# A change to a kernel

A Trainium2 kernel in Tile. Each change is traced through the code before it is run; then its result is given, and at the end why.

## The inputs

From the reference program:

~~~python
D_MODEL = 1024
BATCH = 1
SEQ = 1024
DEPTH = 1
HEAD_DIM = 64
D_MIX = D_MODEL
N_HEADS_A = (D_MIX // 2) // HEAD_DIM
N_KV_A = 2
N_HEADS_B = (D_MIX // 2) // HEAD_DIM
DILATED_CONFIGS = ((128, 1), (512, 4), (2048, 16))
Q_BLOCK = 128
GRID_W = 64
ROPE_THETA = 10000.0
D_FF = 2816
EPS = 1e-6
NEG_INF = -1e30
A_Q = N_HEADS_A * HEAD_DIM
A_KV = N_KV_A * HEAD_DIM
B_QKV = N_HEADS_B * HEAD_DIM
QKV_COLS = A_Q + 2 * A_KV + 3 * B_QKV
QKV_SPLITS = (A_Q, A_Q + A_KV, A_Q + 2 * A_KV, A_Q + 2 * A_KV + B_QKV, A_Q + 2 * A_KV + 2 * B_QKV)
kernel_name = "hybrid_gqa_axial_dilated_macaron_block"
_drawn_inputs = setup_inputs
def setup_inputs(seed: int = 0) -> dict:
    key = jax.random.key(seed)
    ks = jax.random.split(key, 18)
    f32 = jnp.float32
    def w(k, shape, fan_in):
        return jax.random.normal(k, shape, f32) * (fan_in ** -0.5)
    def gain(k, dim):
        return 1.0 + 0.02 * jax.random.normal(k, (DEPTH, dim), f32)
    return {
        "x": jax.random.normal(ks[0], (BATCH, SEQ, D_MODEL), f32),
        "ffn1_pre_g": gain(ks[1], D_MODEL),
        "ffn1_post_g": gain(ks[2], D_MODEL),
        "ffn1_w_gate": w(ks[3], (DEPTH, D_MODEL, D_FF), D_MODEL),
        "ffn1_w_up": w(ks[4], (DEPTH, D_MODEL, D_FF), D_MODEL),
        "ffn1_w_down": w(ks[5], (DEPTH, D_FF, D_MODEL), D_FF),
        "mix_pre_g": gain(ks[6], D_MODEL),
        "mix_post_g": gain(ks[7], D_MODEL),
        "w_qkv": w(ks[8], (DEPTH, D_MODEL, QKV_COLS), D_MODEL),
        "q_norm_g": gain(ks[9], HEAD_DIM),
        "k_norm_g": gain(ks[10], HEAD_DIM),
        "w_out": w(ks[11], (DEPTH, D_MIX, D_MODEL), D_MIX),
        "ffn2_pre_g": gain(ks[12], D_MODEL),
        "ffn2_post_g": gain(ks[13], D_MODEL),
        "ffn2_w_gate": w(ks[14], (DEPTH, D_MODEL, D_FF), D_MODEL),
        "ffn2_w_up": w(ks[15], (DEPTH, D_MODEL, D_FF), D_MODEL),
        "ffn2_w_down": w(ks[16], (DEPTH, D_FF, D_MODEL), D_FF),
    }
def setup_inputs(seed=0):
    import zlib
    import numpy as np
    out = dict(_drawn_inputs(seed))
    spreads = {}
    factors = {'ffn1_pre_g': 2.892,
     'ffn1_post_g': 4.391,
     'mix_post_g': 11.377,
     'q_norm_g': 8.0,
     'k_norm_g': 8.0,
     'ffn2_pre_g': 20.014,
     'ffn2_post_g': 34.048}
    for name, (base, spread) in spreads.items():
        noise = np.random.default_rng([zlib.crc32(name.encode()), seed]).standard_normal(out[name].shape)
        drawn = base * np.exp(spread * noise) if base else spread * noise
        out[name] = __import__('jax').numpy.asarray(drawn.astype(out[name].dtype))
    for name, factor in factors.items():
        out[name] = (out[name] * factor).astype(out[name].dtype)
    return out
~~~

## The kernel

This version passes the check below. Lines that stand in the diff are not repeated here, as marked.

~~~python
import os
from contextlib import ExitStack
import numpy as np
import concourse.bass as bass
import concourse.tile as tile
from concourse import mybir
from concourse.masks import make_identity
from concourse._compat import with_exitstack
F32 = mybir.dt.float32
FR = mybir.dt.float32r
I32 = mybir.dt.int32
AF = mybir.ActivationFunctionType
OP = mybir.AluOpType
AX = mybir.AxisListType
PSUM = bass.MemoryType.PSUM
DRAM = bass.MemoryType.DRAM
S = 1024
D = 1024
DFF = 2816
# ... lines 20 to 31 stand in the diff
    ov = out[0].rearrange("(h u c) d -> c h u d", h=2, c=4)
    def xrow(v, T):
        return v[T // 2, T % 2]
    def f32(ap):
        return ap.bitcast(F32)
    def open_pool(name, **kw):
        kw.setdefault("bufs", 1)
        return tc.alloc_tile_pool(name=name, reuse_waits="tile", **kw)
    const = ctx.enter_context(tc.tile_pool(name="const", bufs=1))
    stat = ctx.enter_context(tc.tile_pool(name="stat", bufs=4))
# ... lines 42 to 48 stand in the diff
    def load_bcast(t, g, scale=None):
        SP.dma_start(t, bass.AP(tensor=g.tensor, offset=g.offset, ap=[[0, 128], [1, g.shape[-1]]]))
        if scale is not None:
            POOL.tensor_scalar(t, t, scale, 1.0, op0=OP.mult, op1=OP.mult)
        return t
    def rstd(ss, n, inv, pool=None):
        a, b, y, t = [(pool or stat).tile([128, n], F32, name="rs_" + c, **({"bufs": 2} if pool else {}))
                      for c in "abyt"]
        DVE.tensor_scalar(a, ss, inv, EPS, op0=OP.mult, op1=OP.add)
        DVE.tensor_scalar(y.bitcast(I32), a.bitcast(I32), 1, None, op0=OP.arith_shift_right)
        DVE.tensor_scalar(b, a, -0.5, None, op0=OP.mult)
        DVE.tensor_scalar(y.bitcast(I32), y.bitcast(I32), -1.0, float(0x5f3759df), op0=OP.mult, op1=OP.add)
        for _ in range(3):
            if n == 1:
                DVE.scalar_tensor_tensor(t, y, b, y, op0=OP.mult, op1=OP.mult)
            else:
                DVE.tensor_tensor(t, y, y, op=OP.mult)
                DVE.tensor_tensor(t, t, b, op=OP.mult)
            DVE.scalar_tensor_tensor(y, t, 1.5, y, op0=OP.add, op1=OP.mult)
        return y
    def rms_scale(src, junk):
        ss = stat.tile([128, 1], F32, name="ss")
        ACT.activation(junk, src, AF.Square, accum_out=ss)
        return rstd(ss, 1, 1.0 / D)
    def rms_scale2(srcs, junks):
        sp = stat.tile([128, 2], F32, name="ss2")
        ss = stat.tile([128, 1], F32, name="ss")
        for n, (src, junk) in enumerate(zip(srcs, junks)):
            ACT.activation(junk, src, AF.Square, accum_out=sp[:, n:n + 1])
        DVE.tensor_tensor(ss, sp[:, 0:1], sp[:, 1:2], op=OP.add)
        return rstd(ss, 1, 1.0 / D)
    def to_actT(T, xn, ps):
        for h in range(2):
            p = ps.tile([128, 4, 128], F32, name="tp")
            for j in range(4):
                k = 4 * h + j
                PE.transpose(out=p[:, j, :], in_=xn[:, 128 * k:128 * k + 128], identity=ident)
            ACT.activation(actT[:, HI, T, 4 * h:4 * h + 4, :], p, AF.Copy)
            DVE.tensor_tensor(actT[:, LO, T, 4 * h:4 * h + 4, :], p, f32(actT[:, HI, T, 4 * h:4 * h + 4, :]),
                              op=OP.subtract)
    def split(hi, lo, raw, eng=POOL):
        ACT.activation(hi, raw, AF.Copy)
        eng.tensor_tensor(lo, raw, f32(hi), op=OP.subtract)
    class Ffn:
        def __init__(self, wg, wu, wd, tag):
            self.wg, self.wu, self.wd, self.tag = wg[0], wu[0], wd[0], tag
            self.W, self.RAW, self.Dn, self.H = {}, {}, {}, {}
            self.last = None
        def open_gu(self):
            self.gu = open_pool("gu" + self.tag, bufs=3, side="right")
        def open_dn(self):
            self.dn = open_pool("dn" + self.tag, bufs=3)
        def open_raw(self, side):
            self.side = side
            self.raw = open_pool("raw" + self.tag, bufs=2, side=side)
        def load_gu(self, g, c=0, n=256):
            for s, w in ((0, self.wg), (1, self.wu)):
                if c == 0:
                    self.RAW[s, g] = self.raw.tile([128, 8, 256], F32, name="rawgu")
                SP.dma_start(self.RAW[s, g][:, :, c:c + n],
                             w[:, 256 * g + c:256 * g + c + n].rearrange("(k p) f -> p k f", p=128))
        def split_gu(self, i):
            for s in range(2):
                w = self.gu.tile([128, 2, 8, 128], FR, name="wgu")
                split(w[:, HI], w[:, LO], self.RAW[s, i // 2][:, :, 128 * (i % 2):128 * (i % 2) + 128])
                self.W[s, i] = w
        def load_dn(self, i):
            r = self.dn.tile([128, D], F32, name="rawdn", bufs=2)
            SP.dma_start(r, self.wd[128 * i:128 * i + 128, :])
            w = (self.last or self.dn).tile([128, 2, D], FR, name="wdn")
            split(w[:, HI], w[:, LO], r)
            self.Dn[i] = w
        def gu_mm(self, i, ps):
            h = (self.last or self.dn).tile([128, 2, NT, 128], FR, name="h")
            self.H[i] = h
            P = {}
            order = [(0, 0, 4), (0, 4, 4), (1, 0, 4), (1, 4, 4)]
            if i == 0:
                order = [(0, 0, 2), (1, 0, 2), (0, 2, 2), (1, 2, 2), (0, 4, 4), (1, 4, 4)]
            for s, t0, nt in order:
                half = t0 // 4
                if (s, half) not in P:
                    P[s, half] = ps.tile([128, 4, 128], F32, name=f"p{s}{half}")
                p = P[s, half]
                w = self.W[s, i]
                n = 0
                for k in range(8):
                    for a, b in PASSES:
                        PE.matmul(p[:, t0 % 4:t0 % 4 + nt, :], w[:, a, k, :], actT[:, b, t0:t0 + nt, k, :],
                                  start=(n == 0), stop=(n == 23))
                        n += 1
                if s == 1 and (t0 + nt) % 4 == 0:
                    sg = self.dn.tile([128, 4, 128], F32, name="sg", bufs=2)
                    ACT.activation(sg, P[0, half], AF.Silu)
                    DVE.tensor_tensor(sg, sg, P[1, half], op=OP.mult)
                    hv = h[:, HI, 4 * half:4 * half + 4, :]
                    ACT.activation(hv, sg, AF.Copy)
                    DVE.tensor_tensor(h[:, LO, 4 * half:4 * half + 4, :], sg, f32(hv), op=OP.subtract)
        def dn_mm(self, chunks, T, y, ps):
            for dh in range(2):
                p = ps.tile([128, 512], F32, name="pd")
                n = 0
                for i in chunks:
                    for a, b in PASSES:
                        PE.matmul(p, self.H[i][:, a, T, :], self.Dn[i][:, b, 512 * dh:512 * dh + 512],
                                  start=(n == 0), stop=(n == 3 * len(chunks) - 1))
                        n += 1
                yv = y[:, T, 512 * dh:512 * dh + 512]
                if chunks[0] == 0:
                    ACT.activation(yv, p, AF.Copy)
                else:
                    DVE.tensor_tensor(yv, yv, p, op=OP.add)
        def run(self, y, psg, psd):
            for i in range(NF):
                g = i // 2
                if i % 2 == 0 and g + 1 < NF // 2:
                    self.load_gu(g + 1)
                if i + 1 < NF:
                    self.split_gu(i + 1)
                if i == NF - 1:
                    self.raw.release()
                    self.last = open_pool("last" + self.tag, side=self.side)
                if i > 0:
                    self.load_dn(i)
                self.gu_mm(i, psg)
                if i % 2 == 0 and 2 <= i < NF - 2:
                    for T in range(NT):
                        self.dn_mm((i - 2, i - 1), T, y, psd)
        def tail(self, T, y, psd):
            self.dn_mm(tuple(range(NF - 4, NF)), T, y, psd)
    f1 = Ffn(f1_g, f1_u, f1_d, "1")
    ypool = open_pool("y1", side="right")
    y = ypool.tile([128, NT, D], F32, name="y")
    f1.open_gu()
    gp = open_pool("gains1")
    f1.open_dn()
    f1.open_raw("left")
    with tc.tile_pool(name="id0", bufs=1) as idp:
        id0 = idp.tile([128, 128], F32, name="id0")
        make_identity(nc, id0)
        DVE.tensor_copy(identr, id0)
    for T in range(NT):
        SP.dma_start(y[:, T, :], xrow(xv, T))
        if T == 0:
            g_pre = load_bcast(gp.tile([128, D], F32, name="gB"), f1_pre)
        if T == 1:
            f1.load_gu(0, 0, 128)
    f1.load_gu(0, 128, 128)
    psd = open_pool("psd", bufs=2, space=PSUM)
    psg = open_pool("psg", space=PSUM)
    for T in range(NT):
        if T == 2:
            f1.split_gu(0)
        if T % 2 == 0:
            xn2 = f1.dn.tile([128, 2, D], F32, name="h")
        xn = xn2[:, T % 2, :]
        junk = f1.dn.tile([128, D], F32, name="rawdn", bufs=2)
        r = rms_scale(y[:, T, :], junk)
        if T % 2 == 0 or T < 2:
            DVE.scalar_tensor_tensor(xn, y[:, T, :], r, g_pre, op0=OP.mult, op1=OP.mult)
        else:
            ACT.activation(xn, y[:, T, :], AF.Copy, scale=r)
            POOL.tensor_tensor(xn, xn, g_pre, op=OP.mult)
        to_actT(T, xn, psd)
    f1.load_dn(0)
    f1.run(y, psg, psd)
    psg.release()
    f1.gu.release()
    COLS = [1792, 2048, 512, 0, 256, 768, 1024, 1280, 1536]
    WQ = {}
    def load_q_raw(j, pool):
        raw = pool.tile([128, 8, 256], F32, name="rawq")
        c = COLS[j]
        for kk in range(2):
            SP.dma_start(raw[:, 4 * kk:4 * kk + 4, :],
                         w_qkv[0][512 * kk:512 * kk + 512, c:c + 256].rearrange("(k p) f -> p k f", p=128))
        return raw
    def split_q(j, pool, raw):
        w = pool.tile([128, 2, 8, 256], FR, name="wq")
        WQ[j] = w
        for kk in range(2):
            split(w[:, HI, 4 * kk:4 * kk + 4, :], w[:, LO, 4 * kk:4 * kk + 4, :], raw[:, 4 * kk:4 * kk + 4, :])
    def qkv_mm(j, T, ps):
        p = ps.tile([128, 256], F32, name="pq", bufs=3)
        n = 0
        for k in range(8):
            for a, b in PASSES:
# ... lines 236 to 243 stand in the diff
    raw1 = load_q_raw(1, wq1)
    gm = []
    for n in range(2):
        t_ = f1.dn.tile([128, 512], F32, name="sg", bufs=2)
        gm.append(load_bcast(t_, mix_pre[:, 512 * n:512 * n + 512]))
    psq = open_pool("psq", space=PSUM)
    def halves(ap):
# ... lines 251 to 257 stand in the diff
            yt = y[:, T, :]
            r = rms_scale2(halves(yt), junk2(psq))
            xr = f1.dn.tile([128, D], F32, name="rawdn", bufs=2)
            SP.dma_start(xr, xrow(xv, T))
            DVE.scalar_tensor_tensor(yt, yt, r, g_post, op0=OP.mult, op1=OP.mult)
            POOL.tensor_tensor(yt, yt, xr, op=OP.add)
            SP.dma_start(x1d[T], yt)
        if 0 <= t - 1 < NT:
            T = t - 1
            yt = y[:, T, :]
            r = rms_scale2(halves(yt), junk2(psq))
            for yh, gh in zip(halves(yt), gm):
# ... lines 270 to 281 stand in the diff
    f1.dn.release()
    gp.release()
    wqm = open_pool("wqm", bufs=2)
    split_q(1, wqm, raw1)
    wq1.release()
    ypool.release()
    setA = [None, open_pool("setA1", side="right")]
    setA[0] = open_pool("setA0", side="right")
    tmp = open_pool("tmpq", bufs=2)
    psq = open_pool("psq2", bufs=2, space=PSUM)
    def rawq(j):
        return load_q_raw(j, RAWP)
    RAWP = open_pool("rawq")
    nxt = rawq(2)
    tabB = tmp.tile([128, NT, 2, 32], F32, name="tabB", bufs=1)
    SP.dma_start(tabB, rope_b)
    TAB = {}
    for nm, g, sc in (("k", kg, None), ("q", qg, 0.125)):
        gt = load_bcast(tmp.tile([128, HD], F32, name="gt"), g, sc)
        tv = tmp.tile([128, NT, 2, HD], F32, name="tab" + nm, bufs=1)
        SP.dma_start(tv, rope_a)
        cc, ss_ = tv[:, :, 0, :], tv[:, :, 1, :]
        POOL.tensor_tensor(cc, cc, gt[:, None, :].to_broadcast([128, NT, HD]), op=OP.mult)
        for hf in range(2):
            for rc in range(2):
                o = 32 * rc + 16 * hf
                s = 32 * rc + 16 * (1 - hf)
                POOL.tensor_tensor(ss_[:, :, o:o + 16], ss_[:, :, o:o + 16],
                                   gt[:, None, s:s + 16].to_broadcast([128, NT, 16]), op=OP.mult)
        TAB[nm] = (cc, ss_)
    SETA = []
    for g in range(2):
# ... lines 314 to 336 stand in the diff
        DVE.tensor_reduce(ss[:, T0:T0 + 4, :], jk.rearrange("p t (h f) -> p t h f", f=HD), axis=AX.X, op=OP.add)
    def a_rope(T, nm, ra, nh, rs):
        cc, ss_ = TAB[nm]
        xs = ra[:, T, 0:64 * nh].rearrange("p (h f) -> p h f", f=HD)
        t2 = tmp.tile([128, 256], F32, name="t2")[:, :64 * nh].rearrange("p (h f) -> p h f", f=HD)
        for hf in range(2):
            for rc in range(2):
                o = 32 * rc + 16 * hf
                s = 32 * rc + 16 * (1 - hf)
                POOL.tensor_tensor(t2[:, :, o:o + 16], xs[:, :, s:s + 16],
                                   ss_[:, T, None, o:o + 16].to_broadcast([128, nh, 16]), op=OP.mult)
        POOL.tensor_tensor(xs, xs, cc[:, T, None, :].to_broadcast([128, nh, HD]), op=OP.mult)
        DVE.tensor_tensor(xs, xs, t2, op=OP.add)
        DVE.tensor_tensor(xs, xs, rs[:, T, :, None].to_broadcast([128, nh, HD]), op=OP.mult)
        return xs
    def post_q(T, g, ra, rs):
        xo = a_rope(T, "q", ra, 4, rs)
        qs = tmp.tile([128, 4, 128], FR, name="qs")
        ACT.activation(qs[:, :, 0:64], xo, AF.Copy)
        DVE.tensor_tensor(qs[:, :, 64:128], xo, f32(qs[:, :, 0:64]), op=OP.subtract)
        p = psq.tile([128, 4, 128], F32, name="pt")
        for h in range(4):
            PE.transpose(out=p.bitcast(FR)[:, h, :], in_=qs[:, h, :], identity=identr)
        ACT.activation(SETA[g][0][:, :, 128 * T:128 * T + 128], p, AF.Copy)
    def post_k(T, ra, rs):
        xo = a_rope(T, "k", ra, 2, rs)
        ks = tmp.tile([128, 2, 2, 2, 64], FR, name="qs")
        xb = xo[:, :, None, :].to_broadcast([128, 2, 2, 64])
        ACT.activation(ks[:, :, 0], xb, AF.Copy)
        DVE.tensor_tensor(ks[:, :, 1], xb, f32(ks[:, :, 0]), op=OP.subtract)
        p = psq.tile([128, 4, 128], F32, name="pt")
        for h in range(2):
            for a in range(2):
                PE.transpose(out=p.bitcast(FR)[:, 2 * h + a, :],
                             in_=ks[:, h, a].rearrange("p d f -> p (d f)"), identity=identr)
        for g in range(2):
            DVE.tensor_copy(SETA[g][1][:, :, 128 * T:128 * T + 128], p[:, 2 * g:2 * g + 2, :])
    def post_v(ra):
        for g in range(2):
# ... lines 376 to 384 stand in the diff
        if 2 <= j <= 4:
            ra = tmp.tile([128, NT, 256], F32, name="ra")
            nh = 2 if j == 2 else 4
# ... lines 388 to 411 stand in the diff
    wqm.release()
    at = open_pool("attn", bufs=2)
    psA = open_pool("psA", bufs=2, space=PSUM)
    def col(ap, T):
        return ap[:, 128 * T:128 * T + 128]
    def normalize(P, w, l):
        il = stat.tile([128, 1], F32, name="il")
        DVE.reciprocal(il, l)
        POOL.tensor_scalar(P[:, 0:w], P[:, 0:w], il, 1.0, op0=OP.mult, op1=OP.mult)
    def scores_a(S, h, T):
        qT, kT, V = S
        sp = psA.tile([128, 1024], F32, name="sp")
        for half in range(2):
            for a in range(2):
                PE.matmul(sp[:, 512 * half:512 * half + 512], col(qT[:, h, :], T),
                          kT[:, a, 512 * half:512 * half + 512], start=(a == 0), stop=(a == 1))
        m = stat.tile([128, 1], F32, name="mx")
        l = stat.tile([128, 1], F32, name="lx")
        P = at.tile([128, 1024], F32, name="P", bufs=3)
        DVE.tensor_reduce(m, sp, axis=AX.X, op=OP.max, negate=True)
        ACT.activation(P, sp, AF.Exp, bias=m, scale=1.0, accum_out=l)
        normalize(P, 1024, l)
        return P
    def scores_b(S, T):
        qT, kT, V = S
        c, h = T // 2, T % 2
        sp = psA.tile([128, 1024], F32, name="sp")
        i0, i1 = 4 * (1 - h) + c, 8 + h
        q = qT[:, 4 * h + c, :]
        for a in range(2):
# ... lines 442 to 463 stand in the diff
            lv = pt[:, LO, b0:b0 + n, 128 * e:128 * e + 128]
            ACT.activation(hv, p[:, 0:n, :], AF.Copy)
            DVE.tensor_tensor(lv, p[:, 0:n, :], f32(hv), op=OP.subtract)
    def finish(o, head, Ts):
        b0 = 64 * (head % 2)
        t1 = at.tile([64, 256], F32, name="ot1")
        ACT.activation(t1, o[64:128, :], AF.Copy)
        t2 = at.tile([128, 256], F32, name="ot2")
        DVE.tensor_tensor(t2[b0:b0 + 64], o[0:64, :], t1, op=OP.add)
        tv = t2[b0:b0 + 64].rearrange("p (t f) -> p t f", t=2)
        hv = actT[b0:b0 + 64, HI, Ts, head // 2, :]
        lv = actT[b0:b0 + 64, LO, Ts, head // 2, :]
        POOL.tensor_scalar(hv, tv, 1.0, 1.0, op0=OP.mult, op1=OP.mult)
# ... lines 477 to 483 stand in the diff
                PE.matmul(o, V[:, k, :], pt[:, a, k, :], start=(n == 0), stop=(n == 15))
                n += 1
        finish(o, head, slice(T, T + 2))
# ... lines 487 to 493 stand in the diff
                PE.matmul(o, V[:, blk, :], pt[:, a, k, :], start=(n == 0), stop=(n == 9))
                n += 1
        for e in range(2):
            blk = 4 * (1 - h) + c + e
            for va, pa in PASSES:
                PE.matmul(o[0:64, 128 * e:128 * e + 128], V[:, blk, 64 * va:64 * va + 64],
                          pt[:, pa, 4, 128 * e:128 * e + 128], start=False, stop=(va == 1), skip_group_check=True)
# ... lines 501 to 546 stand in the diff
    for head in range(8, 16):
        UN += [(head, 2 * c + h, c % 2) for h in range(2) for c in range(4)]
    SB, PTt, PP = {}, {}, {}
    N = len(UN)
    y2 = None
    for i in range(N + 3):
        if i < N:
            head, T, e = UN[i]
            if head < 8:
                PP[i] = scores_a(SETA[head // 4], head % 4, T)
            else:
                PP[i] = scores_b(SB[head], T)
        if 0 <= i - 2 < N:
            head, T, e = UN[i - 2]
            if e == 0:
                PTt[i - 2] = at.tile([128, 2, 8, 256], FR, name="PT")
            transposes(PP.pop(i - 2), PTt[i - 2 - e], e, 8 if head < 8 else 6)
        if 0 <= i - 3 < N:
            head, T, e = UN[i - 3]
            if e == 1:
                if head < 8:
                    pv_a(SETA[head // 4], PTt.pop(i - 4), head, T - 1)
                else:
                    pv_b(SB[head], PTt.pop(i - 4), head, T - 2)
# ... lines 571 to 588 stand in the diff
    f2 = Ffn(f2_g, f2_u, f2_d, "2")
    f2.open_gu()
    f2.open_raw("right")
    gp = open_pool("gains2")
    wo = open_pool("wo")
    WO = []
    for c in range(8):
        w = wo.tile([128, 2, D], FR, name=f"wo{c}")
        split(w[:, HI], w[:, LO], y[:, c, :], POOL if c % 2 else DVE)
        WO.append(w)
    g_mo = load_bcast(y[:, 6, :], mix_post)
    g_pre = load_bcast(y[:, 7, :], f2_pre)
    f2.load_gu(0)
    pso = open_pool("pso", bufs=2, space=PSUM)
    ZT = {}
    for t in range(NT + 2):
        if t < NT:
            T = t
            xr = y[:, T % 2, :]
            SP.dma_start(xr, x1d[T])
            p = pso.tile([128, 1024], F32, name="pz")
            for dh in range(2):
                n = 0
                for c in range(8):
                    for a, b in PASSES:
                        PE.matmul(p[:, 512 * dh:512 * dh + 512], actT[:, a, T, c, :],
                                  WO[c][:, b, 512 * dh:512 * dh + 512], start=(n == 0), stop=(n == 23))
                        n += 1
            z = y[:, 2 + T % 4, :]
            ZT[T] = z
            r = rms_scale2(halves(p), junk2(pso))
            DVE.scalar_tensor_tensor(z, p, r, g_mo, op0=OP.mult, op1=OP.mult)
            POOL.tensor_tensor(z, z, xr, op=OP.add)
            SP.dma_start(x2d[T], z)
        if 0 <= t - 1 < NT:
            T = t - 1
            z = ZT[T]
            r = rms_scale2(halves(z), junk2(pso))
            DVE.scalar_tensor_tensor(z, z, r, g_pre, op0=OP.mult, op1=OP.mult)
        if 0 <= t - 2 < NT:
            if t == 2:
                f2.split_gu(0)
            to_actT(t - 2, ZT[t - 2], pso)
    pso.release()
    wo.release()
    g_post = load_bcast(gp.tile([128, D], F32, name="gB"), f2_post, 0.5)
    f2.open_dn()
    psd = open_pool("psd2", bufs=2, space=PSUM)
    psg = open_pool("psg2", space=PSUM)
    f2.load_dn(0)
    f2.run(y, psg, psd)
    psg.release()
    psj = open_pool("psj", space=PSUM)
    for T in range(NT):
        xr = f2.dn.tile([128, D], F32, name="rawdn", bufs=2)
        SP.dma_start(xr, x2d[T])
        f2.tail(T, y, psd)
        yt = y[:, T, :]
        r = rms_scale2(halves(yt), junk2(psj))
        for n in range(2):
            yh = yt[:, 512 * n:512 * n + 512]
            DVE.scalar_tensor_tensor(yh, yh, r, g_post[:, 512 * n:512 * n + 512], op0=OP.mult, op1=OP.mult)
            (DVE if T >= NT - 1 else POOL).tensor_tensor(yh, yh, xr[:, 512 * n:512 * n + 512], op=OP.add)
            if T >= NT - 1:
                SP.dma_start(xrow(ov, T)[:, 512 * n:512 * n + 512], yh)
        if T < NT - 1:
            SP.dma_start(xrow(ov, T), yt)
    psj.release()
    psd.release()
    f2.dn.release()
    gp.release()
    f2.last.release()
    f2.gu.release()
    ypool.release()
def _positions():
    p = np.arange(S)
    return 4 * (p % 256) + p // 256
def _rope(pos, dim):
    f = np.power(10000.0, (-np.arange(0, dim, 2, dtype=np.float32) / np.float32(dim)).astype(np.float64))
    ang = (pos.astype(np.float32)[:, None] * f.astype(np.float32)[None, :]).astype(np.float64)
    c, s = np.cos(ang).astype(np.float32), np.sin(ang).astype(np.float32)
    return np.concatenate([c, c], -1), np.concatenate([-s, s], -1)
def _constants():
    t = _positions()
    rc, rs = _rope(t // 64, HD // 2)
    cc, cs = _rope(t % 64, HD // 2)
    a = np.stack([np.concatenate([rc, cc], -1), np.concatenate([rs, cs], -1)], 1)
    b = np.stack([z[:, 32:] for z in _rope(t, HD)], 1)
    def lay(z):
        return np.ascontiguousarray(z.reshape(NT, 128, 2, -1).transpose(1, 0, 2, 3)).astype(np.float32)
    def count(d, own):
        n = np.zeros(d.shape, np.int64)
        for w, dil in ((128, 1), (512, 4), (2048, 16)):
# ... lines 682 to 698 stand in the diff
def kernel(**inputs):
    import concourse.bacc as _bacc
    from concourse.bass_utils import run_bass_kernel_spmd as _run
# ... lines 702 to 708 stand in the diff
    args.append(nc.dram_tensor("out_0_dram", (1, S, D), F32, kind="ExternalOutput").ap())
    with tile.TileContext(nc) as tc:
        tile_macaron_block(tc, *args)
    r = _run(nc, [arrays], core_ids=[0])
    return r.results[0]["out_0_dram"]
~~~

## The check

Each version is built for the chip and then run in the instruction-level simulator with its race detector on. The run must end, and the outputs must be finite and agree with the reference within bounds. A version can fail by a data race, a semaphore race, a deadlock, NaN or inf, wrong values, a read of memory that it has not written, or a refusal by the build. The simulator fills memory that was never written with NaN and refuses most reads of bytes that still belong to an earlier tile. Tile gives a tile its slot at its first write; tiles of one tag take their slots in the order in which the code first writes them, while other ready work may be reordered; a deadlock over slots is found when the kernel is built.

## Change 1, to the kernel above

~~~diff
--- before.py
+++ after.py
@@ -20,12 +20,13 @@
 NF = DFF // 128
 HD = 64
 NT = S // 128
+LAG = 1
 EPS = 1e-6
 HI, LO = 0, 1
 PASSES = ((HI, HI), (HI, LO), (LO, HI))
 @with_exitstack
 def tile_macaron_block(ctx, tc, x, f1_pre, f1_post, f1_g, f1_u, f1_d, mix_pre, mix_post, w_qkv,
-                       qg, kg, w_out, f2_pre, f2_post, f2_g, f2_u, f2_d, rope_a, rope_b, mask_s, mask_r, out):
+                       qg, kg, w_out, f2_pre, f2_post, f2_g, f2_u, f2_d, rope_a, rope_b, mask, out):
     nc = tc.nc
     PE, ACT, DVE, POOL, SP = nc.tensor, nc.scalar, nc.vector, nc.gpsimd, nc.sync
     xv = x[0].rearrange("(h u c) d -> c h u d", h=2, c=4)
@@ -42,7 +43,8 @@
     dram = ctx.enter_context(tc.tile_pool(name="scratch", bufs=1, space=DRAM))
     x1d = dram.tile([NT, 128, D], F32, name="x1d")
     x2d = dram.tile([NT, 128, D], F32, name="x2d")
-    bqd = dram.tile([3, 128, NT, 512], F32, name="bqd")
+    qkd = dram.tile([2, 8, 128, 8, 128], FR, name="qkd")
+    vd = dram.tile([8, 128, 8, 128], FR, name="vd")
     identr = const.tile([128, 128], FR, name="identr")
     actT = const.tile([128, 2, NT, 8, 128], FR, name="actT")
     ident = f32(identr)
@@ -236,8 +238,12 @@
                 PE.matmul(p, actT[:, a, T, k, :], WQ[j][:, b, k, :], start=(n == 0), stop=(n == 23))
                 n += 1
         return p
-    def store_b(kind, half, T, st):
-        SP.dma_start(bqd[kind, :, T, 256 * half:256 * half + 256], st)
+    def store_v(half, T, p, pool):
+        st = pool.tile([128, 4, 128], FR, name="vst", bufs=2)
+        p4 = p.rearrange("p (h f) -> p h f", h=4)
+        ACT.activation(st[:, :, 0:64], p4, AF.Copy)
+        DVE.tensor_tensor(st[:, :, 64:128], p4, f32(st[:, :, 0:64]), op=OP.subtract)
+        SP.dma_start(vd[4 * half:4 * half + 4, :, 4 * (T % 2) + T // 2, :].rearrange("h p f -> p h f"), st)
     wq1 = open_pool("wq1", side="right")
     g_post = load_bcast(gp.tile([128, D], F32, name="gB"), f1_post, 0.5)
     split_q(0, wq1, load_q_raw(0, wq1))
@@ -251,7 +257,7 @@
         return [ap[:, 0:512], ap[:, 512:1024]]
     def junk2(ps):
         return [ps.tile([128, 512], F32, name="junk", bufs=1) for _ in range(2)]
-    for t in range(NT + 3):
+    for t in range(NT + 5):
         if t < NT:
             T = t
             f1.tail(T, y, psd)
@@ -270,12 +276,9 @@
                 DVE.scalar_tensor_tensor(yh, yh, r, gh, op0=OP.mult, op1=OP.mult)
         if 0 <= t - 2 < NT:
             to_actT(t - 2, y[:, t - 2, :], psd)
-        if 0 <= t - 3 < NT:
-            T = t - 3
-            p = qkv_mm(0, T, psq)
-            st = wq1.tile([128, 256], F32, name="st", bufs=2)
-            ACT.activation(st, p, AF.Copy)
-            store_b(2, 0, T, st)
+        if 0 <= t - 5 < NT:
+            T = t - 5
+            store_v(0, T, qkv_mm(0, T, psq), wq1)
     psq.release()
     psd.release()
     f1.last.release()
@@ -314,23 +317,30 @@
         SETA.append((setA[g].tile([128, 4, 1024], FR, name="aq"), setA[g].tile([128, 2, 1024], FR, name="ak"),
                      setA[g].tile([128, NT, 128], FR, name="av")))
     def evac_b(j, T, p):
-        kind, half = (2, 1) if j == 1 else divmod(j - 5, 2)
-        st = tmp.tile([128, 256], F32, name="st", bufs=3)
-        if kind == 2:
-            ACT.activation(st, p, AF.Copy)
-        else:
-            sc = 0.125 if kind == 0 else 1.0
-            t2 = tmp.tile([128, 256], F32, name="t2")
-            p4, s4, t4 = [z.rearrange("p (h e f) -> p h e f", h=4, e=2) for z in (p, st, t2)]
-            for hf in range(2):
-                DVE.scalar_tensor_tensor(s4[:, :, hf, :], p4[:, :, hf, :], sc,
-                                         tabB[:, T, None, 0, :].to_broadcast([128, 4, 32]),
-                                         op0=OP.mult, op1=OP.mult)
-                DVE.scalar_tensor_tensor(t4[:, :, hf, :], p4[:, :, 1 - hf, :], sc if hf else -sc,
-                                         tabB[:, T, None, 1, :].to_broadcast([128, 4, 32]),
-                                         op0=OP.mult, op1=OP.mult)
-            POOL.tensor_tensor(st, st, t2, op=OP.add)
-        store_b(kind, half, T, st)
+        kind, half = divmod(j - 5, 2)
+        sc = 0.125 if kind == 0 else 1.0
+        st = tmp.tile([128, 256], F32, name="st", bufs=2)
+        t2 = tmp.tile([128, 256], F32, name="t2")
+        p4, s4, t4 = [z.rearrange("p (h e f) -> p h e f", h=4, e=2) for z in (p, st, t2)]
+        for hf in range(2):
+            DVE.scalar_tensor_tensor(s4[:, :, hf, :], p4[:, :, hf, :], sc,
+                                     tabB[:, T, None, 0, :].to_broadcast([128, 4, 32]),
+                                     op0=OP.mult, op1=OP.mult)
+            DVE.scalar_tensor_tensor(t4[:, :, hf, :], p4[:, :, 1 - hf, :], sc if hf else -sc,
+                                     tabB[:, T, None, 1, :].to_broadcast([128, 4, 32]),
+                                     op0=OP.mult, op1=OP.mult)
+        POOL.tensor_tensor(st, st, t2, op=OP.add)
+        return st
+    def post_b(j, T, st):
+        kind, half = divmod(j - 5, 2)
+        qs = tmp.tile([128, 4, 128], FR, name="qs")
+        split(qs[:, :, 0:64], qs[:, :, 64:128], st.rearrange("p (h f) -> p h f", h=4))
+        p = psq.tile([128, 4, 128], F32, name="pt")
+        for h in range(4):
+            PE.transpose(out=p.bitcast(FR)[:, h, :], in_=qs[:, h, :], identity=identr)
+        so = tmp.tile([128, 4, 128], FR, name="vst")
+        ACT.activation(so, p, AF.Copy)
+        SP.dma_start(qkd[kind, 4 * half:4 * half + 4, :, 4 * (T % 2) + T // 2, :].rearrange("h p f -> p h f"), so)
     def head_ss(ra, nh, ss, T0):
         jk = psq.tile([128, 4, 256], F32, name="jk", bufs=1)[:, :, 0:64 * nh]
         ACT.activation(jk, ra[:, T0:T0 + 4, 0:64 * nh], AF.Square)
@@ -376,9 +386,12 @@
             V = SETA[g][2]
             src = ra[:, :, 128 + 64 * g:192 + 64 * g]
             split(V[:, :, 0:64], V[:, :, 64:128], src)
-    pend = None
+    todo = []
+    step = 0
+    def drain(lag):
+        while todo and todo[0][0] + lag <= step:
+            todo.pop(0)[1]()
     for j in range(1, 9):
-        cur, pend = pend, None
         if j + 1 < 9:
             split_q(j + 1, wqm, nxt)
             nxt = rawq(j + 2) if j + 2 < 9 else None
@@ -388,24 +401,27 @@
             ss = tmp.tile([128, NT, nh], F32, name="ssA")
         for T in range(NT):
             p = qkv_mm(j, T, psq)
-            if 2 <= j <= 4:
+            step += 1
+            if j == 1:
+                store_v(1, T, p, tmp)
+            elif j <= 4:
                 ACT.activation(ra[:, T, :], p, AF.Copy)
                 if T % 4 == 3:
                     head_ss(ra, nh, ss, T - 3)
             else:
-                evac_b(j, T, p)
-            if cur is not None:
-                cur(T)
+                todo.append((step, lambda j=j, T=T, st=evac_b(j, T, p): post_b(j, T, st)))
+            drain(LAG)
         if 2 <= j <= 4:
             rs = rstd(ss.rearrange("p t h -> p (t h)"), NT * nh, 1.0 / HD, tmp).rearrange("p (t h) -> p t h", h=nh)
-            if j == 2:
-                def pend(T, ra=ra, rs=rs):
-                    post_k(T, ra, rs)
+            for T in range(NT):
+                if j == 2:
+                    todo.append((step + T, lambda T=T, ra=ra, rs=rs: post_k(T, ra, rs)))
                     if T == 0:
-                        post_v(ra)
-            else:
-                def pend(T, ra=ra, rs=rs, g=j - 3):
-                    post_q(T, g, ra, rs)
+                        todo.append((step + T, lambda ra=ra: post_v(ra)))
+                else:
+                    todo.append((step + T, lambda T=T, ra=ra, rs=rs, g=j - 3: post_q(T, g, ra, rs)))
+    step += 100
+    drain(0)
     psq.release()
     RAWP.release()
     tmp.release()
@@ -442,22 +458,18 @@
             PE.matmul(sp[:, 0:512], q, kT[:, a, 4 * h:4 * h + 4, :], start=(a == 0), stop=(a == 1))
         for a in range(2):
             PE.matmul(sp[:, 512:768], q, kT[:, a, i0:i1 + 1:i1 - i0, :], start=(a == 0), stop=(a == 1))
-        m2 = stat.tile([128, 2], F32, name="mx2")
         m = stat.tile([128, 1], F32, name="mx")
         l = stat.tile([128, 1], F32, name="lx")
         P = at.tile([128, 1024], F32, name="P", bufs=3)
-        DVE.tensor_tensor_reduce(P[:, 0:512], sp[:, 0:512], mS[:, 3 - c:7 - c, :].rearrange("p c b -> p (c b)"),
-                                 1.0, -3.0e38, op0=OP.add, op1=OP.max, accum_out=m2[:, 0:1])
-        DVE.tensor_tensor_reduce(P[:, 512:768], sp[:, 512:768], mR[:, 4 * h + c, :],
-                                 1.0, -3.0e38, op0=OP.add, op1=OP.max, accum_out=m2[:, 1:2])
-        DVE.tensor_scalar(m, m2[:, 0:1], m2[:, 1:2], -1.0, op0=OP.max, op1=OP.mult)
-        ACT.activation(P[:, 0:768], P[:, 0:768], AF.Exp, bias=m, scale=1.0, accum_out=l)
+        DVE.tensor_tensor_reduce(P[:, 0:768], sp[:, 0:768], mB[:, 4 * h + c, :], -1.0, 3.0e38,
+                                 op0=OP.add, op1=OP.min, accum_out=m)
+        ACT.activation(P[:, 0:768], P[:, 0:768], AF.Exp, bias=m, scale=-1.0, accum_out=l)
         normalize(P, 768, l)
         return P
     def transposes(P, pt, e, nb):
         for b0 in range(0, nb, 4):
             n = min(4, nb - b0)
-            p = psA.tile([128, 4, 128], F32, name="pt")
+            p = psA.tile([128, 4, 128], F32, name="pt", bufs=3)
             for j in range(n):
                 PE.transpose(out=p[:, j, :], in_=col(P, b0 + j), identity=ident)
             hv = pt[:, HI, b0:b0 + n, 128 * e:128 * e + 128]
@@ -477,7 +489,7 @@
         POOL.tensor_tensor(lv, tv, f32(hv), op=OP.subtract)
     def pv_a(S, pt, head, T):
         V = S[2]
-        o = psA.tile([128, 256], F32, name="po")
+        o = psA.tile([128, 256], F32, name="po", bufs=1)
         n = 0
         for k in range(8):
             for a in range(2):
@@ -487,7 +499,7 @@
     def pv_b(S, pt, head, T):
         V = S[2]
         c, h = T // 2, T % 2
-        o = psA.tile([128, 256], F32, name="po")
+        o = psA.tile([128, 256], F32, name="po", bufs=1)
         n = 0
         for k, blk in [(k, 4 * h + k) for k in range(4)] + [(5, 8 + h)]:
             for a in range(2):
@@ -501,46 +513,24 @@
         finish(o, head, slice(T, T + 3, 2))
     def prep_b(head):
         hb = head - 8
-        c = 64 * hb
         qT = bt.tile([128, 8, 128], FR, name="bqT")
         kT = bt.tile([128, 2, 10, 128], FR, name="bkT")
         V = bt.tile([128, 10, 128], FR, name="bV")
-        nat = []
-        for n_, nm in enumerate(("bq", "bk", "bv")):
-            z = bt.tile([128, NT, 64], F32, name=nm, bufs=1)
-            SP.dma_start(z, bqd[n_, :, :, c:c + 64])
-            nat.append(z)
-        vx = bt.tile([128, 2, 64], F32, name="bvx", bufs=1)
+        SB[head] = (qT, kT, V)
+        SP.dma_start(qT, qkd[0, hb])
+        for a in range(2):
+            for dup in range(2):
+                SP.dma_start(kT[64 * dup:64 * dup + 64, a, 0:8, :], qkd[1, hb, 64 * a:64 * a + 64])
+        SP.dma_start(V[:, 0:8, :], vd[hb])
         for h in range(2):
             u0 = 0 if h == 0 else 96
             for cc in range(4):
-                SP.dma_start(vx[32 * cc:32 * cc + 32, h, :], bqd[2, u0:u0 + 32, 2 * cc + 1 - h, c:c + 64])
-        vb = V[:, 0:8, :].rearrange("p (h c) f -> p c h f", h=2)
-        vn = nat[2].rearrange("p (c h) f -> p c h f", h=2)
-        split(vb[:, :, :, 0:64], vb[:, :, :, 64:128], vn)
-        split(V[:, 8:10, 0:64], V[:, 8:10, 64:128], vx)
+                SP.dma_start(V[32 * cc:32 * cc + 32, 8 + h, :], vd[hb, u0:u0 + 32, 4 * (1 - h) + cc, :])
+        yield
         for h in range(2):
-            qn = nat[0][:, h::2, :]
-            qs = bt.tile([128, 4, 128], FR, name="bqs", bufs=1)
-            split(qs[:, :, 0:64], qs[:, :, 64:128], qn)
-            p = psA.tile([128, 4, 128], F32, name="pt")
-            for t in range(4):
-                PE.transpose(out=p.bitcast(FR)[:, t, :], in_=qs[:, t, :], identity=identr)
-            ACT.activation(qT[:, 4 * h:4 * h + 4, :], p, AF.Copy)
-            kn = nat[1][:, h::2, None, :].to_broadcast([128, 4, 2, 64])
-            khi = bt.tile([128, 4, 2, 64], FR, name="bkh", bufs=1)
-            klo = bt.tile([128, 4, 2, 64], FR, name="bkl", bufs=1)
-            split(khi, klo, kn)
-            u0 = 0 if h == 1 else 96
-            for a, kk in ((HI, khi), (LO, klo)):
-                p = psA.tile([128, 4, 128], F32, name="pt")
-                for t in range(4):
-                    PE.transpose(out=p.bitcast(FR)[:, t, :], in_=kk[:, t].rearrange("p d f -> p (d f)"),
-                                 identity=identr)
-                (DVE.tensor_copy if a else (lambda o_, i_: ACT.activation(o_, i_, AF.Copy)))(
-                    kT[:, a, 4 * h:4 * h + 4, :], p)
-                DVE.tensor_copy(kT[:, a, 9 - h, :].rearrange("p (c i) -> p c i", c=4), p[:, :, u0:u0 + 32])
-        return qT, kT, V
+            u0 = 0 if h == 0 else 96
+            POOL.tensor_copy(kT[:, :, 8 + h, :].rearrange("p a (c i) -> p a c i", c=4),
+                             f32(kT[:, :, 4 * (1 - h):8 - 4 * h, u0:u0 + 32]))
     UN = []
     for head in range(8):
         UN += [(head, T, T % 2) for T in range(NT)]
@@ -571,18 +561,20 @@
         if i == 4 * 8 + 3:
             setA[0].release()
             bt = open_pool("bt", bufs=2)
-            mS = bt.tile([128, 7, 128], F32, name="mS", bufs=1)
-            SP.dma_start(mS, mask_s)
-            mR = bt.tile([128, 8, 256], F32, name="mR", bufs=1)
-            SP.dma_start(mR, mask_r)
+            mB = bt.tile([128, 8, 768], F32, name="mB", bufs=1)
+            SP.dma_start(mB, mask)
         if i == 8 * 8 + 3:
             setA[1].release()
             ypool = open_pool("y2", side="right")
             y = ypool.tile([128, NT, D], F32, name="y")
             for c in range(8):
                 SP.dma_start(y[:, c, :], w_out[0][128 * c:128 * c + 128, :])
-        if i >= 56 and i % 8 == 4 and 8 <= i // 8 + 1 < 16:
-            SB[i // 8 + 1] = prep_b(i // 8 + 1)
+        hn = i // 8 + 1
+        if 8 <= hn < 16:
+            if i % 8 == 0:
+                prep = prep_b(hn)
+            if i % 8 in (0, 4):
+                next(prep, None)
     psA.release()
     bt.release()
     at.release()
@@ -682,17 +674,17 @@
             n += (d % dil == 0) & (d <= w // 2 // dil * dil)
         return np.where((n > 0) & own, np.log(np.maximum(n, 1)), -1e30).astype(np.float32)
     u = np.arange(128)
-    ms = count(np.abs(4 * (u - u[:, None, None]) + np.arange(-3, 4)[:, None]), True)
-    mr = np.empty((128, 8, 256), np.float32)
+    k = np.arange(4)[:, None]
+    m = np.empty((128, 8, 768), np.float32)
     for h in range(2):
         for c in range(4):
+            t = m[:, 4 * h + c]
+            t[:, 0:512] = count(np.abs(4 * (u - u[:, None, None]) + k - c), True).reshape(128, 512)
             o = (128 if h == 0 else -128) + u
-            mr[:, 4 * h + c, 0:128] = count(np.abs(4 * (o - u[:, None])), True)
+            t[:, 512:640] = count(np.abs(4 * (o - u[:, None])), True)
             o = (128 if h == 0 else -32) + np.arange(32)
-            cc = np.arange(4)[:, None]
-            d = np.abs(4 * (o - u[:, None, None]) + cc - c)
-            mr[:, 4 * h + c, 128:256] = count(d, cc != c).reshape(128, 128)
-    return lay(a), lay(b), ms, mr
+            t[:, 640:768] = count(np.abs(4 * (o - u[:, None, None]) + k - c), k != c).reshape(128, 128)
+    return lay(a), lay(b), m
 _INS = ["x", "ffn1_pre_g", "ffn1_post_g", "ffn1_w_gate", "ffn1_w_up", "ffn1_w_down", "mix_pre_g", "mix_post_g",
         "w_qkv", "q_norm_g", "k_norm_g", "w_out", "ffn2_pre_g", "ffn2_post_g", "ffn2_w_gate", "ffn2_w_up",
         "ffn2_w_down"]
@@ -702,7 +694,7 @@
     nc = _bacc.Bacc("TRN2", target_bir_lowering=False, num_devices=1)
     arrays, args = {}, []
     items = [(n, np.ascontiguousarray(inputs[n])) for n in _INS]
-    items += list(zip(("rope_a", "rope_b", "mask_s", "mask_r"), _constants()))
+    items += list(zip(("rope_a", "rope_b", "mask"), _constants()))
     for name, a in items:
         arrays[f"in_{name}_dram"] = a
         args.append(nc.dram_tensor(f"in_{name}_dram", a.shape, mybir.dt.from_np(a.dtype), kind="ExternalInput").ap())
~~~

### Trace

1. The diff, hunk by hunk.
 - `LAG = 1` is added; the arguments `mask_s, mask_r` become `mask`.
 - DRAM `bqd` (F32) becomes `qkd` [2,8,128,8,128] and `vd` [8,128,8,128], both `FR`.
 - `store_b` becomes `store_v`, with tag `vst`, two engine ops and a DMA on SP.
 - The first mixing loop runs to `NT + 5`, and its QKV step lags by 5 instead of 3.
 - `evac_b` returns `st` (bufs 3 to 2). A new `post_b` uses tags `qs`, `pt`, `vst` and a DMA into `qkd`.
 - `pend` becomes a FIFO `todo` with `step` and `drain`.
 - `scores_b` uses one negated reduce with `mB`. In PSUM, `pt` has bufs 3 and `po` bufs 1.
 - `prep_b` becomes a generator that loads `qT`, `kT`, `V` by DMA, with a POOL copy for the halo.
 - The mask load, the `prep` calls, `_constants` and the argument list follow.

2. PSUM in `psA`: `sp` is 4096 bytes, two banks times 2 = 4. `pt` takes 3 and `po` 1, so the total is 8 of 8. In `psq2`, `pq` 3, `jk` 2 and `pt` 2 give 7, unchanged.

3. Space in `bt`. Before: `bqT` 8, `bkT` 20, `bV` 10, `mS` 3.5, `mR` 8, three naturals 6, `bvx` 0.5, `bqs`, `bkh`, `bkl` 6, which sums to 62 KiB. After: 8 + 20 + 10 + `mB` 24 = 62 KiB. `tmp` grows by 4 KiB for `vst` and shrinks by 1 for `st`; `wq1` grows by 2. No total is formed here for these two.

4. Does the negated softmax keep its sign? Taking the fourth argument as a factor on the op0 result, P = -(s + mask), and `op1=OP.min` from 3.0e38 gives m = -max(s + mask). Then `scale=-1.0, bias=m` gives exp(s + mask - max). A masked entry holds 1e30, below 3.0e38, and its exponential is 0. The formula closes under that reading.

5. Mask layout: column k*128+b in `t[:, 0:512]` uses offset 4(b-u) + k - c. The old slice `mS[:, 3 - c:7 - c]` began at offset -c, the same values. Columns 512:640 and 640:768 repeat the two old halves of `mR`. The values agree.

6. Head data layout: T = 2c + h goes to block 4h + c through `4 * (T % 2) + T // 2`. `qT[:, 4 * h + c, :]` reads it so. `kT[64 * dup:64 * dup + 64, a, 0:8, :]` takes rows 64a:64a+64, so each a holds the same part twice, as the old `kk` transposes did. Halo for h=0: blocks 4:8, columns 0:32; for h=1: blocks 0:4, columns 96:128. Both match the old `9 - h` writes. Element counts are 2·4·32 on both sides of the POOL copy, and both are in SBUF.

7. First mixing loop: with `t - 5`, T=0 is projected at t=5, T=7 at t=12, and `range(13)` ends at 12. `to_actT` writes T at t = T+2, earlier. All eight rows are covered.

8. The operands of the new DMAs. `SP.dma_start(vd[4 * half:4 * half + 4, ...], st)` has an `FR` destination and an `FR` source. `SP.dma_start(qkd[kind, ...], so)`, `SP.dma_start(qT, qkd[0, hb])`, the `kT` loads and both `V` loads likewise have `FR` destinations. Do equal dtypes make this a plain copy? The Trainium skill's "DMA: Bandwidth & Descriptors" says that a float32r source is read as float32, so a float32r destination always casts. It adds that a casting DMA belongs to the GpSimd path only and that this is enforced at build time. SP is a hardware descriptor path. The printed DMAs of the old code had F32 on both ends: `bqd`, `x1d`, the raw weights and the natural heads. FR tiles were filled by engine ops such as `split`, and `identr` by `DVE.tensor_copy(identr, id0)`. No bitcast stands on any of the new DMAs. The first is met in `store_v(0, 0, ...)` at t=5, while the instruction is being created.

9. Does the FIFO keep the order that `st` needs? Let s be `step` after j=4. `todo` then holds post_q at s, s+1, ..., s+7.
 - j=5, T=0: step s+1. `evac_b` writes st0 at once, and its post_b goes to the tail. `drain(1)` pops only q0, since s+1+1 > s+1.
 - T=1: evac writes st1, and q1 pops.
 - T=2: evac writes st2 in a tag with `bufs=2`. Its slot is st0's, whose readers are in post_b(5,0), still behind q2..q7.
 - T=7: step s+8. q7 pops, then b0 to b6.
 So b0 comes in the code after all eight evacuations.

10. Can reordering rescue st2 by running b0 early? b0 writes `qs`, and the `qs` tag is first written in code order, after q3..q7. Each post_q first needs a `t2` (bufs 2). In code order these are evac2, q2, evac3, q3. The `t2` of evac2 and of evac3 are held until `POOL.tensor_tensor(st, st, t2, ...)`, which needs st2 and st3. q3's `t2` then has no slot, q3's `qs` is never written, and b0's `qs` cannot precede it. The cycle is st2 → b0 → `qs` order → q3 → `t2` of evac2 → st2. This is a slot deadlock on every schedule, found when scheduling runs on leaving the tile context.

11. The generator: `next` at i%8==0 issues the loads and at 4 the halo copy. `SB[head]` for head 8 is set at i=56, and scores begin at i=64. After i=60 the copy is in place. The dependencies go through tiles that Tile tracks, so nothing is unordered here.

12. Weighing. Two faults stand on every schedule: FR-destination DMAs on SP, refused at the instruction, and the slot cycle on `st`, `qs` and `t2`, found only at scheduling after all instructions exist. The refusal comes first. Should the builder accept a float32r-to-float32r copy on SP, the deadlock would follow. The forecast is a build refusal, with the deadlock as the second possibility.

Verdict before the run: the build refuses it (chance of passing: 3 in 100).

### Result

The version was refused by the build.

~~~text
ValueError: only gpsimd can initiate dmas that cast (dtypes that differ, or float32r to float32r), but attempted to cast in_=AP(tensor=Tile(name='vst_4854', shape=VecI64([128, 4, 128]), dtype=dt.float32r, base_partition=0, manual_sbuf_range=None, manual_base_name=None, donated_from=None), offset=0, ap=[[512, 128], [128, 4], [1, 128]], const_val=None, runtime_checks=(), dep_tracking_offset=None) to out=AP(tensor=Tile(name='vd_66', shape=VecI64([8, 128, 8, 128]), dtype=dt.float32r, base_partition=0, manual_sbuf_range=None, manual_base_name=None, donated_from=None), offset=0, ap=[[1024, 128], [131072, 4], [1, 128]], const_val=None, runtime_checks=(), dep_tracking_offset=None)
  line 703, in kernel: tile_macaron_block(tc, *args)
  line 281, in tile_macaron_block: store_v(0, T, qkv_mm(0, T, psq), wq1)
  line 246, in store_v: SP.dma_start(vd[4 * half:4 * half + 4, :, 4 * (T % 2) + T // 2, :].rearrange("h p f -> p h f"), st)
~~~

## Trying a fix

Step 8 found it: line 246, reached from line 281, issues `vst_4854` to `vd_66` on SP, float32r at both ends. The repair stores F32 views and casts loads on POOL into FR tiles. Steps 9 and 10's slot cycle needs `todo` drained by due step.

~~~diff
--- before.py
+++ after.py
@@ -44,6 +44,6 @@
     x1d = dram.tile([NT, 128, D], F32, name="x1d")
     x2d = dram.tile([NT, 128, D], F32, name="x2d")
-    qkd = dram.tile([2, 8, 128, 8, 128], FR, name="qkd")
-    vd = dram.tile([8, 128, 8, 128], FR, name="vd")
+    qkd = dram.tile([2, 8, 128, 8, 128], F32, name="qkd")
+    vd = dram.tile([8, 128, 8, 128], F32, name="vd")
     identr = const.tile([128, 128], FR, name="identr")
     actT = const.tile([128, 2, NT, 8, 128], FR, name="actT")
@@ -244,5 +244,5 @@
         ACT.activation(st[:, :, 0:64], p4, AF.Copy)
         DVE.tensor_tensor(st[:, :, 64:128], p4, f32(st[:, :, 0:64]), op=OP.subtract)
-        SP.dma_start(vd[4 * half:4 * half + 4, :, 4 * (T % 2) + T // 2, :].rearrange("h p f -> p h f"), st)
+        SP.dma_start(vd[4 * half:4 * half + 4, :, 4 * (T % 2) + T // 2, :].rearrange("h p f -> p h f"), f32(st))
     wq1 = open_pool("wq1", side="right")
     g_post = load_bcast(gp.tile([128, D], F32, name="gB"), f1_post, 0.5)
@@ -341,5 +341,5 @@
         so = tmp.tile([128, 4, 128], FR, name="vst")
         ACT.activation(so, p, AF.Copy)
-        SP.dma_start(qkd[kind, 4 * half:4 * half + 4, :, 4 * (T % 2) + T // 2, :].rearrange("h p f -> p h f"), so)
+        SP.dma_start(qkd[kind, 4 * half:4 * half + 4, :, 4 * (T % 2) + T // 2, :].rearrange("h p f -> p h f"), f32(so))
     def head_ss(ra, nh, ss, T0):
         jk = psq.tile([128, 4, 256], F32, name="jk", bufs=1)[:, :, 0:64 * nh]
@@ -390,4 +390,5 @@
     step = 0
     def drain(lag):
+        todo.sort(key=lambda e: e[0])
         while todo and todo[0][0] + lag <= step:
             todo.pop(0)[1]()
@@ -518,13 +519,13 @@
         V = bt.tile([128, 10, 128], FR, name="bV")
         SB[head] = (qT, kT, V)
-        SP.dma_start(qT, qkd[0, hb])
+        POOL.dma_start(qT, qkd[0, hb])
         for a in range(2):
             for dup in range(2):
-                SP.dma_start(kT[64 * dup:64 * dup + 64, a, 0:8, :], qkd[1, hb, 64 * a:64 * a + 64])
-        SP.dma_start(V[:, 0:8, :], vd[hb])
+                POOL.dma_start(kT[64 * dup:64 * dup + 64, a, 0:8, :], qkd[1, hb, 64 * a:64 * a + 64])
+        POOL.dma_start(V[:, 0:8, :], vd[hb])
         for h in range(2):
             u0 = 0 if h == 0 else 96
             for cc in range(4):
-                SP.dma_start(V[32 * cc:32 * cc + 32, 8 + h, :], vd[hb, u0:u0 + 32, 4 * (1 - h) + cc, :])
+                POOL.dma_start(V[32 * cc:32 * cc + 32, 8 + h, :], vd[hb, u0:u0 + 32, 4 * (1 - h) + cc, :])
         yield
         for h in range(2):
~~~

The SP stores now have F32 at both ends, and every load that casts to float32r is issued by POOL. With the stable sort, q1 and b0 leave at j=5, T=1, before the third `st` is written, so two slots suffice. No tile grows. The remaining risks are the simulator's handling of float32r casts, the reading of the -1.0 factor in the negated reduce, and slot waits around the head loads at i=72. Chance of passing: 77 in 100.

The patched version passed the check.

The run confirms that the build takes the F32 stores on SP and the casting loads on POOL, and that outputs agree; the patched version was not run on a chip. The patch cures the refusal. It moves the head loads from SP to the queue that also runs `normalize`; F32 views of the destinations would be another place to mend. The sort was never run alone, so its need rests on the recount.

## Why change 1 failed

A float32r destination makes a DMA a cast even from a float32r source, and only GpSimd may start a cast; the Trainium skill's DMA page and the message both give this. Before the change `bqd` and its `st` tiles were F32, and engine ops filled the `FR` tiles.

A second rule, shown by recount and not by a run: a tile's last reader must not itself wait for work that needs the slot it holds. Standing later in the code is not enough, since ready work may be reordered. In the patched version the loads of head 10 at i=72 stand before the last `pv_b` of head 8 at i=74, and the build takes it. Steps 9 and 10 differ because the order of first writes in `qs` and `t2` ties the reader to the waiting work. The old `pend` queued no reader of `st`.

On a chip. The build refuses this version, so no program exists and nothing reaches a chip.

The trace in hindsight. Step 8 decided it, naming the rule, the first call and its trip t=5; the message confirms all three.

The patched version keeps the arithmetic, the mask and the indexing that steps 4 to 6 read, with the head loads now on POOL, and its outputs agree with the reference. That supports the assumed factor in step 4, the mask layout and the head layout. Its build also shows that the space left open in step 3 suffices.

The slot cycle of steps 9 and 10 was not reached by a run, since the refusal came first; the recount supports it. In the patched version the sort in `drain` places post_b(5,0), key s+1, right after q1. It is then issued at step s+2, before the third `st` at s+3.

To carry over. When a change routes float32r tiles through DRAM, check both operand dtypes of each `dma_start` and its issuing engine: equal float32r dtypes still count as a cast, which only gpsimd may start.
